# Re-slotting of the bias-table stage in the first phase and of the first gated-attention stage in the third phase of the stage schedule

A Trainium2 kernel in raw Bass, reviewed for correctness before it was run.

## The reference

~~~python
import math
import jax, jax.numpy as jnp
from jax import lax
import numpy as np
D_MODEL = 2048
BATCH = 1
SEQ = 256
DEPTH = 1
HEAD_DIM = 64
MIX_WIDTH = D_MODEL
SWA_WIDTH = 3 * MIX_WIDTH // 8
SWA_HEADS = SWA_WIDTH // HEAD_DIM
SWA_KV_HEADS = SWA_HEADS // 3
SWA_GROUP = SWA_HEADS // SWA_KV_HEADS
WINDOW = 128
SWA_BLOCK = 128
REL_BUCKETS = 32
REL_MAX_DIST = 128
GLA_WIDTH = 3 * MIX_WIDTH // 8
GLA_HEADS = 4
GLA_DV = GLA_WIDTH // GLA_HEADS
GLA_DK = GLA_DV // 2
GLA_LOWRANK = 16
GLA_CHUNK = 64
GATE_NORMALIZER = 16.0
GATE_LOG_MIN = -1.0
SB_WIDTH = MIX_WIDTH - SWA_WIDTH - GLA_WIDTH
SB_HEADS = SB_WIDTH // HEAD_DIM
SB_BLOCK = 128
D_FF = 4 * D_MODEL
RMS_EPS = 1e-6
NEG_INF = -1e30
PROJ_SIZES = (
    SWA_WIDTH, SWA_KV_HEADS * HEAD_DIM, SWA_KV_HEADS * HEAD_DIM,
    GLA_HEADS * GLA_DK, GLA_HEADS * GLA_DK, GLA_WIDTH, GLA_WIDTH, GLA_LOWRANK,
    SB_WIDTH, SB_WIDTH, SB_WIDTH,
)
PROJ_WIDTH = sum(PROJ_SIZES)
def rmsnorm(x, gain, eps=RMS_EPS):
    xf = x.astype(jnp.float32)
    y = xf * lax.rsqrt(jnp.mean(xf * xf, axis=-1, keepdims=True) + eps)
    return (y * gain.astype(jnp.float32)).astype(x.dtype)
def t5_causal_bucket(dist):
    max_exact = REL_BUCKETS // 2
    is_small = dist < max_exact
    ratio = jnp.log(jnp.maximum(dist, 1).astype(jnp.float32) / max_exact) / math.log(REL_MAX_DIST / max_exact)
    large = max_exact + (ratio * (REL_BUCKETS - max_exact)).astype(jnp.int32)
    large = jnp.minimum(large, REL_BUCKETS - 1)
    return jnp.where(is_small, dist, large)
def swa_sink_attention(q, k, v, sinks, rel_bias):
    B, S = q.shape[:2]
    nb = S // SWA_BLOCK
    qb = q.reshape(B, nb, SWA_BLOCK, SWA_KV_HEADS, SWA_GROUP, HEAD_DIM)
    kb = k.reshape(B, nb, SWA_BLOCK, SWA_KV_HEADS, HEAD_DIM)
    vb = v.reshape(B, nb, SWA_BLOCK, SWA_KV_HEADS, HEAD_DIM)
    pad = ((0, 0), (1, 0), (0, 0), (0, 0), (0, 0))
    kw = jnp.concatenate([jnp.pad(kb, pad)[:, :-1], kb], axis=2)
    vw = jnp.concatenate([jnp.pad(vb, pad)[:, :-1], vb], axis=2)
    logits = jnp.einsum('bnqhgd,bnkhd->bnhgqk', qb, kw).astype(jnp.float32) * (HEAD_DIM ** -0.5)
    qpos = jnp.arange(SWA_BLOCK) + SWA_BLOCK
    kpos = jnp.arange(2 * SWA_BLOCK)
    dist = qpos[:, None] - kpos[None, :]
    in_window = (dist >= 0) & (dist < WINDOW)
    key_abs = jnp.arange(nb)[:, None] * SWA_BLOCK - SWA_BLOCK + kpos[None, :]
    mask = in_window[None, :, :] & (key_abs >= 0)[:, None, :]
    bias = rel_bias.astype(jnp.float32)[t5_causal_bucket(jnp.maximum(dist, 0))]
    bias = bias.transpose(2, 0, 1).reshape(SWA_KV_HEADS, SWA_GROUP, SWA_BLOCK, 2 * SWA_BLOCK)
    logits = jnp.where(mask[None, :, None, None], logits + bias[None, None], NEG_INF)
    sink_col = jnp.broadcast_to(
        sinks.astype(jnp.float32).reshape(1, 1, SWA_KV_HEADS, SWA_GROUP, 1, 1),
        logits.shape[:-1] + (1,))
    probs = jax.nn.softmax(jnp.concatenate([logits, sink_col], axis=-1), axis=-1)[..., :-1]
    out = jnp.einsum('bnhgqk,bnkhd->bnqhgd', probs.astype(v.dtype), vw)
    return out.reshape(B, S, SWA_HEADS * HEAD_DIM)
def gla_chunked(q, k, v, log_gate):
    B, S, H, dk = q.shape
    dv = v.shape[-1]
    n = S // GLA_CHUNK
    f32 = jnp.float32
    q = (q.astype(f32) * dk ** -0.5).reshape(B, n, GLA_CHUNK, H, dk)
    k = k.astype(f32).reshape(B, n, GLA_CHUNK, H, dk)
    v = v.astype(f32).reshape(B, n, GLA_CHUNK, H, dv)
    b = jnp.cumsum(log_gate.reshape(B, n, GLA_CHUNK, H, dk), axis=2)
    b_last = b[:, :, -1:]
    q_dec = q * jnp.exp(b)
    k_inv = k * jnp.exp(-b)
    k_end = k * jnp.exp(b_last - b)
    causal = jnp.tril(jnp.ones((GLA_CHUNK, GLA_CHUNK), dtype=bool))
    scores = jnp.where(causal, jnp.einsum('bnthk,bnshk->bnhts', q_dec, k_inv), 0.0)
    o_intra = jnp.einsum('bnhts,bnshv->bnthv', scores, v)
    d_state = jnp.einsum('bnshk,bnshv->bnhkv', k_end, v)
    decay = jnp.exp(b_last[:, :, 0])
    def step(state, inp):
        dec, ds = inp
        return dec[..., None] * state + ds, state
    init = jnp.zeros((B, H, dk, dv), f32)
    _, s_prev = lax.scan(step, init, (decay.swapaxes(0, 1), d_state.swapaxes(0, 1)))
    s_prev = s_prev.swapaxes(0, 1)
    o_inter = jnp.einsum('bnthk,bnhkv->bnthv', q_dec, s_prev)
    return (o_intra + o_inter).reshape(B, S, H, dv)
def stick_breaking_attention(q, k, v):
    B, S, H, D = q.shape
    nb = S // SB_BLOCK
    qb = q.reshape(B, nb, SB_BLOCK, H, D).swapaxes(0, 1)
    kpos = jnp.arange(S)
    scale = D ** -0.5
    def block(args):
        q_blk, i = args
        z = jnp.einsum('bqhd,bshd->bhqs', q_blk, k).astype(jnp.float32) * scale
        qpos = i * SB_BLOCK + jnp.arange(SB_BLOCK)
        strict = kpos[None, :] < qpos[:, None]
        log_beta = jax.nn.log_sigmoid(z)
        log_1m_beta = jnp.where(strict, jax.nn.log_sigmoid(-z), 0.0)
        between = lax.cumsum(log_1m_beta, axis=3, reverse=True) - log_1m_beta
        w = jnp.where(strict, jnp.exp(log_beta + between), 0.0)
        return jnp.einsum('bhqs,bshd->bqhd', w.astype(v.dtype), v)
    out = lax.map(block, (qb, jnp.arange(nb)))
    return out.swapaxes(0, 1).reshape(B, S, H * D)
def token_mixing(h, w_in, sinks, rel_bias, gla_gate_w, gla_gate_b, gla_norm,
                 swa_out_norm, sb_out_norm, w_out):
    B, S, _ = h.shape
    proj = h @ w_in
    split_at = np.cumsum(PROJ_SIZES)[:-1].tolist()
    aq, ak, av, bq, bk, bv, br, blr, cq, ck, cv = jnp.split(proj, split_at, axis=-1)
    out_a = swa_sink_attention(
        aq.reshape(B, S, SWA_HEADS, HEAD_DIM),
        ak.reshape(B, S, SWA_KV_HEADS, HEAD_DIM),
        av.reshape(B, S, SWA_KV_HEADS, HEAD_DIM), sinks, rel_bias)
    out_a = rmsnorm(out_a, swa_out_norm)
    gate_pre = (blr @ gla_gate_w + gla_gate_b).astype(jnp.float32)
    log_gate = jnp.maximum(jax.nn.log_sigmoid(gate_pre) / GATE_NORMALIZER, GATE_LOG_MIN)
    o_b = gla_chunked(
        bq.reshape(B, S, GLA_HEADS, GLA_DK),
        bk.reshape(B, S, GLA_HEADS, GLA_DK),
        bv.reshape(B, S, GLA_HEADS, GLA_DV),
        log_gate.reshape(B, S, GLA_HEADS, GLA_DK))
    o_b = rmsnorm(o_b, gla_norm).reshape(B, S, GLA_WIDTH).astype(h.dtype)
    out_b = o_b * jax.nn.silu(br)
    out_c = stick_breaking_attention(
        cq.reshape(B, S, SB_HEADS, HEAD_DIM),
        ck.reshape(B, S, SB_HEADS, HEAD_DIM),
        cv.reshape(B, S, SB_HEADS, HEAD_DIM))
    out_c = rmsnorm(out_c, sb_out_norm)
    mixed = jnp.concatenate([out_a, out_b, out_c], axis=-1)
    return mixed @ w_out
def squared_relu_mlp(h, w1, w2):
    return jnp.square(jax.nn.relu(h @ w1)) @ w2
def first_inputs(seed: int = 0) -> dict:
    key = jax.random.key(seed)
    ks = jax.random.split(key, 15)
    f32 = jnp.float32
    def nrm(k, shape, scale):
        return jax.random.normal(k, shape, f32) * scale
    def gain(k, shape):
        return 1.0 + 0.05 * jax.random.normal(k, shape, f32)
    return {
        'x': nrm(ks[0], (BATCH, SEQ, D_MODEL), 1.0),
        'norm_mix': gain(ks[1], (DEPTH, D_MODEL)),
        'w_in': nrm(ks[2], (DEPTH, D_MODEL, PROJ_WIDTH), D_MODEL ** -0.5),
        'swa_sinks': nrm(ks[3], (DEPTH, SWA_HEADS), 0.5),
        'rel_bias': nrm(ks[4], (REL_BUCKETS, SWA_HEADS), 0.5),
        'gla_gate_w': nrm(ks[5], (DEPTH, GLA_LOWRANK, GLA_HEADS * GLA_DK), GLA_LOWRANK ** -0.5),
        'gla_gate_b': nrm(ks[6], (DEPTH, GLA_HEADS * GLA_DK), 0.1),
        'gla_norm': gain(ks[7], (DEPTH, GLA_DV)),
        'swa_out_norm': gain(ks[8], (DEPTH, SWA_WIDTH)),
        'sb_out_norm': gain(ks[9], (DEPTH, SB_WIDTH)),
        'w_out': nrm(ks[10], (DEPTH, MIX_WIDTH, D_MODEL), MIX_WIDTH ** -0.5),
        'norm_mlp': gain(ks[11], (DEPTH, D_MODEL)),
        'w_mlp_in': nrm(ks[12], (DEPTH, D_MODEL, D_FF), D_MODEL ** -0.5),
        'w_mlp_out': nrm(ks[13], (DEPTH, D_FF, D_MODEL), D_FF ** -0.5),
        'norm_final': gain(ks[14], (D_MODEL,)),
    }
def first_block(x, norm_mix, w_in, swa_sinks, rel_bias, gla_gate_w, gla_gate_b, gla_norm,
              swa_out_norm, sb_out_norm, w_out, norm_mlp, w_mlp_in, w_mlp_out, norm_final):
    for l in range(DEPTH):
        h = rmsnorm(x, norm_mix[l])
        x = x + token_mixing(h, w_in[l], swa_sinks[l], rel_bias, gla_gate_w[l], gla_gate_b[l],
                             gla_norm[l], swa_out_norm[l], sb_out_norm[l], w_out[l])
        h = rmsnorm(x, norm_mlp[l])
        x = x + squared_relu_mlp(h, w_mlp_in[l], w_mlp_out[l])
    return rmsnorm(x, norm_final)
HEAD_DIM_2 = 128
N_Q_HEADS = 8
N_KV_HEADS = 2
GQA_GROUP = N_Q_HEADS // N_KV_HEADS
ATTN_WIDTH = N_Q_HEADS * HEAD_DIM_2
KV_WIDTH = N_KV_HEADS * HEAD_DIM_2
BLOCK = 128
SPAN = BLOCK + 2 * WINDOW
N_BUCKETS = 32
MAX_DISTANCE = 128
POOL_SIZES = (2, 4, 8, 16)
N_POOL_GROUPS = len(POOL_SIZES)
POOL_WIDTH = D_MODEL // 2
POOL_GROUP_WIDTH = POOL_WIDTH // N_POOL_GROUPS
SPLIT_WIDTHS = (ATTN_WIDTH, KV_WIDTH, KV_WIDTH, ATTN_WIDTH, POOL_WIDTH, POOL_WIDTH)
SPLIT_POINTS = tuple(int(s) for s in np.cumsum(SPLIT_WIDTHS)[:-1])
IN_WIDTH = int(sum(SPLIT_WIDTHS))
N_BRANCHES = 2
EPS = 1e-6
NEG_INF_2 = -1e30
def rmsnorm_2(x, g):
    xf = x.astype(jnp.float32)
    xf = xf * lax.rsqrt(jnp.mean(xf * xf, axis=-1, keepdims=True) + EPS)
    return xf.astype(x.dtype) * g
def t5_bucket(rel):
    half = N_BUCKETS // 2
    max_exact = half // 2
    ret = jnp.where(rel > 0, half, 0)
    n = jnp.abs(rel)
    nf = jnp.maximum(n, 1).astype(jnp.float32)
    large = max_exact + (jnp.log(nf / max_exact) / math.log(MAX_DISTANCE / max_exact)
                         * (half - max_exact)).astype(jnp.int32)
    large = jnp.minimum(large, half - 1)
    return ret + jnp.where(n < max_exact, n, large)
def windowed_gqa(q, k, v, rel_table, sink):
    B, S, _ = q.shape
    nblk = S // BLOCK
    qb = q.reshape(B, nblk, BLOCK, N_KV_HEADS, GQA_GROUP, HEAD_DIM_2)
    pad = ((0, 0), (WINDOW, WINDOW), (0, 0), (0, 0))
    kp = jnp.pad(k.reshape(B, S, N_KV_HEADS, HEAD_DIM_2), pad)
    vp = jnp.pad(v.reshape(B, S, N_KV_HEADS, HEAD_DIM_2), pad)
    idx = jnp.arange(nblk)[:, None] * BLOCK + jnp.arange(SPAN)[None, :]
    kw = kp[:, idx]
    vw = vp[:, idx]
    logits = jnp.einsum('bnqkgd,bntkd->bnkgqt', qb, kw).astype(jnp.float32) * (HEAD_DIM_2 ** -0.5)
    rel = jnp.arange(SPAN)[None, :] - WINDOW - jnp.arange(BLOCK)[:, None]
    bias = rel_table[t5_bucket(rel)]
    bias = jnp.transpose(bias, (2, 0, 1)).reshape(N_KV_HEADS, GQA_GROUP, BLOCK, SPAN)
    key_pos = idx - WINDOW
    key_ok = (key_pos >= 0) & (key_pos < S)
    valid = (jnp.abs(rel) <= WINDOW)[None] & key_ok[:, None, :]
    logits = jnp.where(valid[None, :, None, None], logits + bias.astype(jnp.float32), NEG_INF_2)
    sink_l = jnp.broadcast_to(sink.astype(jnp.float32).reshape(N_KV_HEADS, GQA_GROUP, 1, 1),
                              logits.shape[:-1] + (1,))
    probs = jax.nn.softmax(jnp.concatenate([logits, sink_l], axis=-1), axis=-1)[..., :-1]
    out = jnp.einsum('bnkgqt,bntkd->bnqkgd', probs.astype(vw.dtype), vw)
    return out.reshape(B, S, ATTN_WIDTH)
def multiscale_pool(u, w_grp, scale):
    B, S, _ = u.shape
    ug = u.reshape(B, S, N_POOL_GROUPS, POOL_GROUP_WIDTH).astype(jnp.float32)
    cs = jnp.pad(jnp.cumsum(ug, axis=1), ((0, 0), (1, 0), (0, 0), (0, 0)))
    pos = jnp.arange(S)
    outs = []
    for gi, w in enumerate(POOL_SIZES):
        lo = jnp.clip(pos - w // 2, 0, S)
        hi = jnp.clip(pos + w // 2, 0, S)
        cnt = (hi - lo).astype(jnp.float32)[None, :, None]
        outs.append((cs[:, hi, gi] - cs[:, lo, gi]) / cnt - ug[:, :, gi])
    pooled = jnp.stack(outs, axis=2).astype(u.dtype)
    mixed = jnp.einsum('bsgc,gcd->bsgd', pooled, w_grp).reshape(B, S, POOL_WIDTH)
    return mixed * scale
def hybrid_layer(x, c, rel_table, w_ada, b_ada, pre_g, post_g, w_in, sink,
                 w_pool_grp, pool_scale, w_br_attn, w_br_pool, w_merge, b_merge, w_out):
    mod = jax.nn.silu(c) @ w_ada + b_ada
    shift, scale, gate = jnp.split(mod, 3, axis=-1)
    h = rmsnorm_2(x, pre_g) * (1.0 + scale[:, None]) + shift[:, None]
    proj = h @ w_in
    q, k, v, gate_a, u, gate_p = jnp.split(proj, SPLIT_POINTS, axis=-1)
    y_a = windowed_gqa(q, k, v, rel_table, sink) * jax.nn.silu(gate_a)
    y_p = multiscale_pool(u, w_pool_grp, pool_scale) * jax.nn.silu(gate_p)
    g = jax.nn.sigmoid(h @ w_merge + b_merge)
    g_a, g_p = jnp.split(g, N_BRANCHES, axis=-1)
    merged = g_a * (y_a @ w_br_attn) + g_p * (y_p @ w_br_pool)
    o = merged @ w_out
    return x + gate[:, None] * rmsnorm_2(o, post_g)
def second_inputs(seed: int = 0) -> dict:
    key = jax.random.key(seed)
    ks = jax.random.split(key, 18)
    D = D_MODEL
    nrm = lambda k, shape, s: jax.random.normal(k, shape, jnp.float32) * s
    return {
        "x": nrm(ks[0], (BATCH, SEQ, D), 1.0),
        "c": nrm(ks[1], (BATCH, D), 1.0),
        "rel_bias_table": nrm(ks[2], (N_BUCKETS, N_Q_HEADS), 0.5),
        "w_ada": nrm(ks[3], (DEPTH, D, 3 * D), 0.1 * D ** -0.5),
        "b_ada": nrm(ks[4], (DEPTH, 3 * D), 0.02),
        "pre_norm_g": 1.0 + nrm(ks[5], (DEPTH, D), 0.05),
        "post_norm_g": 1.0 + nrm(ks[6], (DEPTH, D), 0.05),
        "w_in": nrm(ks[7], (DEPTH, D, IN_WIDTH), D ** -0.5),
        "attn_sink": nrm(ks[8], (DEPTH, N_Q_HEADS), 0.5),
        "w_pool_group": nrm(ks[9], (DEPTH, N_POOL_GROUPS, POOL_GROUP_WIDTH, POOL_GROUP_WIDTH),
                            POOL_GROUP_WIDTH ** -0.5),
        "pool_scale": 1.0 + nrm(ks[10], (DEPTH, POOL_WIDTH), 0.1),
        "w_branch_attn": nrm(ks[11], (DEPTH, ATTN_WIDTH, D), ATTN_WIDTH ** -0.5),
        "w_branch_pool": nrm(ks[12], (DEPTH, POOL_WIDTH, D), POOL_WIDTH ** -0.5),
        "w_merge": nrm(ks[13], (DEPTH, D, N_BRANCHES * D), D ** -0.5),
        "b_merge": nrm(ks[14], (DEPTH, N_BRANCHES * D), 0.02),
        "w_out": nrm(ks[15], (DEPTH, D, D), D ** -0.5),
    }
def second_block(x, c, rel_bias_table, w_ada, b_ada, pre_norm_g, post_norm_g, w_in, attn_sink,
              w_pool_group, pool_scale, w_branch_attn, w_branch_pool, w_merge, b_merge, w_out):
    for l in range(DEPTH):
        x = hybrid_layer(x, c, rel_bias_table, w_ada[l], b_ada[l], pre_norm_g[l], post_norm_g[l],
                         w_in[l], attn_sink[l], w_pool_group[l], pool_scale[l],
                         w_branch_attn[l], w_branch_pool[l], w_merge[l], b_merge[l], w_out[l])
    return x
def setup_inputs(seed=0):
    out = dict(first_inputs(seed))
    for name, value in second_inputs(seed + 1).items():
        if name != "x":
            out[name + "_2"] = value
    return out
def reference(
    x, norm_mix, w_in, swa_sinks, rel_bias, gla_gate_w, gla_gate_b, gla_norm, swa_out_norm,
    sb_out_norm, w_out, norm_mlp, w_mlp_in, w_mlp_out, norm_final, c_2, rel_bias_table_2,
    w_ada_2, b_ada_2, pre_norm_g_2, post_norm_g_2, w_in_2, attn_sink_2, w_pool_group_2,
    pool_scale_2, w_branch_attn_2, w_branch_pool_2, w_merge_2, b_merge_2, w_out_2,
):
    x = first_block(
        x, norm_mix, w_in, swa_sinks, rel_bias, gla_gate_w, gla_gate_b, gla_norm, swa_out_norm,
        sb_out_norm, w_out, norm_mlp, w_mlp_in, w_mlp_out, norm_final,
    )
    return second_block(
        x, c_2, rel_bias_table_2, w_ada_2, b_ada_2, pre_norm_g_2, post_norm_g_2, w_in_2,
        attn_sink_2, w_pool_group_2, pool_scale_2, w_branch_attn_2, w_branch_pool_2, w_merge_2,
        b_merge_2, w_out_2,
    )
_drawn_inputs = setup_inputs
def setup_inputs(seed=0):
    import zlib
    import numpy as np
    out = dict(_drawn_inputs(seed))
    spreads = {}
    factors = {'swa_sinks': 4.109,
     'gla_gate_b': 4.218,
     'gla_norm': 3.739,
     'sb_out_norm': 2.838,
     'rel_bias_table_2': 8.0,
     'b_ada_2': 2.762,
     'pre_norm_g_2': 8.0,
     'post_norm_g_2': 8.0,
     'attn_sink_2': 8.0,
     'pool_scale_2': 8.0,
     'b_merge_2': 39.248,
     'swa_out_norm': 2.961}
    for name, (base, spread) in spreads.items():
        noise = np.random.default_rng([zlib.crc32(name.encode()), seed]).standard_normal(out[name].shape)
        drawn = base * np.exp(spread * noise) if base else spread * noise
        out[name] = __import__('jax').numpy.asarray(drawn.astype(out[name].dtype))
    for name, factor in factors.items():
        out[name] = (out[name] * factor).astype(out[name].dtype)
    return out
~~~

## The kernel before

This version passed the check below.

Parts that the change does not touch are left out, as marked.

~~~python
import math
from contextlib import ExitStack
import numpy as np
import concourse.bass as bass
from concourse import mybir
from concourse.alu_op_type import AluOpType as ALU
P = 128
D_MODEL = 2048
TOK = 256
NT = TOK // P
KC = D_MODEL // P
NW = 512
D_FF = 4 * D_MODEL
EPS = 1e-6
NEG = -1e30
HD = 64
SWA_HEADS, SWA_KV, SWA_GROUP, SWA_W = 12, 4, 3, 768
GLA_HEADS, GLA_DK, GLA_DV, GLA_RANK, GLA_CHUNK = 4, 96, 192, 16, 64
SB_HEADS, SB_W = 8, 512
Q_HEADS2, KV_HEADS2, HD2 = 8, 2, 128
POOL_SIZES = (2, 4, 8, 16)
PGW = 256
PAD = max(POOL_SIZES) // 2
BUCKETS = 32
WINDOW = 128
TAB = 512
BUCKET_ROWS = BUCKETS + 1
RAW, SPLIT, AHEAD = 8, 4, 3
SUB = 2
WARM_UP = (2, 3, 4)
ADA_W = 3 * D_MODEL // 4
GRP = 32
FOLD = slice(32, 32 + GRP)
ADA_ROWS = 3 * D_MODEL // P
V_MIX, V_MLP, V_PRE, V_GAIN, V_C, V_POOL, V_FIN, V_MER, V_COLS = 0, 16, 32, 48, 64, 80, 88, 104, 136
C_ID, C_TRI, C_REV, C_SUFFIX, C_STRICT, C_NEG, C_ONES, C_CHUNK = range(8)
def constants():
    a, b = np.arange(P)[:, None], np.arange(P)[None, :]
    same = (a // GLA_CHUNK) == (b // GLA_CHUNK)
    chunk = np.zeros((P, P))
    chunk[:, 0], chunk[:, 1] = np.arange(P) < GLA_CHUNK, np.arange(P) >= GLA_CHUNK
    chunk[:, FOLD] = np.arange(P)[:, None] % GRP == np.arange(GRP)[None, :]
    mats = [a == b, (a <= b) & same, (a > b) & same, a >= b, a < b,
            np.where(a < b, 0.0, NEG), np.ones((P, P)), chunk]
    mats = np.stack([np.asarray(m, np.float32) for m in mats], 1)
    def buckets(n, exact, span):
        f = np.float32
        ratio = np.log(np.maximum(n, 1).astype(f) / f(exact)).astype(f) / f(math.log(WINDOW / exact))
        large = exact + (ratio * f(span - exact)).astype(np.int32)
        return np.where(n < exact, n, np.minimum(large, span - 1))
    dist = np.arange(TAB) - (TOK - 1)
    one = np.zeros((2, BUCKET_ROWS, TAB), np.float32)
    causal = np.where((dist >= 0) & (dist < WINDOW), buckets(np.maximum(dist, 0), BUCKETS // 2, BUCKETS), BUCKETS)
    half = BUCKETS // 2
    both = np.where(-dist > 0, half, 0) + buckets(np.abs(dist), half // 2, half)
    both = np.where(np.abs(dist) <= WINDOW, both, BUCKETS)
    one[0, causal, np.arange(TAB)] = 1.0
    one[1, both, np.arange(TAB)] = 1.0
    one = np.ascontiguousarray(one.transpose(1, 0, 2))
    edge = np.ones((len(POOL_SIZES), 2, PAD), np.float32)
    for g, w in enumerate(POOL_SIZES):
        for k in range(PAD):
            edge[g, 0, k] = np.float32(w) / np.float32(min(k + w // 2, w))
            edge[g, 1, k] = np.float32(w) / np.float32(min(w // 2 + PAD - k, w))
    return mats, one, edge
SWA_END = SWA_W + 2 * SWA_KV * HD
BLR_AT = SWA_END + 2 * GLA_HEADS * GLA_DK + 2 * GLA_HEADS * GLA_DV
SB_AT = BLR_AT + GLA_RANK
TAIL_AT = SWA_END + 4 * NW
ALL = tuple(range(KC // SUB))
IN_COLS = [(0, NW), (NW, NW), (2 * NW, SWA_END - 2 * NW),
           (SB_AT, NW), (SB_AT + NW, NW), (SB_AT + 2 * NW, NW),
           (TAIL_AT, SB_AT - TAIL_AT)] + [(SWA_END + k * NW, NW) for k in range(4)]
IN2_COLS = [(2 * NW, NW), (0, NW), (NW, NW), (5 * NW, NW), (6 * NW, NW),
            (3 * NW, NW), (4 * NW, NW), (7 * NW, NW), (8 * NW, NW)]
O_BANK = [2, 3, 0, 1]
IN2_TURNED = [2, 4, 4, 4, 4, 4, 4, 4, 4]
def straight_subs():
    def block(w, col, n, pairs, lhs, bank, first=True, last=True, turned=0):
        return [(w, P * SUB * p, col, n, lhs, SUB * p, bank, first and k == 0, last and k == len(pairs) - 1, turned)
                for k, p in enumerate(pairs)]
    first = []
    for b, (col, n) in enumerate(IN_COLS):
        first += block("w_in", col, n, ALL, "X", b % 2)
    swa_sb, gla = (0, 1, 2, 6, 7), (3, 4, 5)
    first += block("w_out", 0, NW, swa_sb, "X", 1, last=False)
    first += block("w_out", NW, NW, swa_sb, "X", 0, last=False)
    first += block("w_out", 0, NW, gla, "X", 1, first=False)
    first += block("w_out", NW, NW, gla, "X", 0, first=False)
    first += block("w_out", 2 * NW, NW, ALL, "X", 1)
    first += block("w_out", 3 * NW, NW, ALL, "X", 0)
    third = []
    for b, (col, n) in enumerate(IN2_COLS):
        third += block("w_in_2", col, n, ALL, "Y", (b + 1) % 2, turned=IN2_TURNED[b])
    fifth = []
    for n in range(4):
        fifth += block("w_out_2", n * NW, NW, ALL, "M", O_BANK[n])
    return {"P1": first, "P3": third, "P5": fifth}
STRAIGHT = straight_subs()
QUARTERS = 4
ADA_OPS = [0, 2, 4, 6, 7, 9, 11, 13, 14, 16, 18, 20, 21, 23, 25, 27, 28, 30, 32, 34, 35, 37, 39, 41, 42, 44, 46, 48,
           49, 51, 53, 55]
ADA_LOADS = [5 + 7 * _v // 2 for _v in range(16)]
MLP_SUBS, MERGE_SUBS = 8 * len(ALL), 3 * len(ALL)
PHASE = {}
_at = 0
for _name, _n, _turns in (("P1", len(STRAIGHT["P1"]), None), ("P2", MLP_SUBS, QUARTERS),
                          ("P3", len(STRAIGHT["P3"]), None), ("P4", MERGE_SUBS, QUARTERS),
                          ("P5", len(STRAIGHT["P5"]), None)):
    PHASE[_name] = (_at, _n, _turns)
    _at += _n * (_turns or 1)
SUBS = _at
OUT_AT = 8 * len(IN_COLS)
HALVED = 28
SWA_PAIRS = [(0, 3), (1, 4), (2, 5), (6, 9), (7, 10), (8, 11), (12, 13), (14, 15)]
SWA_ORDER = [(0, 3, 1, 4, 2, 5), (6, 9, 7, 10, 8, 11), (0, 3, 1, 4, 2, 5, 6, 9, 7, 10, 8, 11)]
SB_ORDER = (0, 2, 1, 3)
STAGES = []
def stage(phase, slot, name, P=0, A=0, D=0, G=0):
    STAGES.append((phase, slot, name, dict(P=P, A=A, D=D, G=G)))
for _k in range(8):
    stage("P1", max(-1, _k - 2), f"x_T{_k}", P=1, A=1, D=1)
stage("P1", 5, "bias_tab", P=1, A=1)
stage("P1", 6, "x_stat", A=2, G=2)
stage("P1", 7, "in0", A=1)
stage("P1", 9, "vectors", D=1)
stage("P1", 15, "in1", A=1)
stage("P1", 17, "swa_T", P=1, A=1, D=1)
stage("P1", 23, "in2", A=1)
for _g, _s in enumerate((24, 30, 36)):
    stage("P1", _s, f"swa_L{_g}", P=1, D=4)
    if _g == 1:
        stage("P1", 31, "in3", A=1)
    stage("P1", _s + 2, f"swa_E{_g}", A=2)
    if _g == 2:
        stage("P1", 39, "sb_T0", P=1, A=1, D=1)
    stage("P1", _s + 4, f"swa_S{_g}", P=1, A=1, D=3)
    if _g == 2:
        stage("P1", 40, "in4", A=1)
    stage("P1", _s + 5, f"swa_V{_g}", P=1, D=1)
stage("P1", 42, "sb_T1", P=1, A=1, D=1)
stage("P1", 43, "sb_Z0", P=1, A=2)
stage("P1", 44, "sb_P0", A=2)
stage("P1", 46, "sb_Q0", D=2)
stage("P1", 49, "sb_S0", P=1, D=2)
stage("P1", 50, "in5", A=1)
stage("P1", 52, "sb_W0", A=1)
stage("P1", 55, "sb_V0", P=1, D=1)
stage("P1", 56, "sb_Z1", P=1, A=2)
stage("P1", 57, "sb_P1", A=2)
stage("P1", 57, "gla_ones", G=1)
stage("P1", 59, "sb_Q1", D=2)
stage("P1", 60, "in6", A=1)
stage("P1", 62, "sb_S1", P=1, D=2)
stage("P1", 64, "sb_W1", A=1)
stage("P1", 64, "in7", A=1)
stage("P1", 65, "sb_V1", P=1, D=1)
stage("P1", 66, "gla_A", P=1, A=1)
stage("P1", 66, "sb_N", A=2, G=2)
stage("P1", 68, "gla_B", P=1, A=3)
stage("P1", 69, "sb_M", D=1)
stage("P1", 70, "gla_K", D=2)
stage("P1", 71, "in8", A=1)
stage("P1", 72, "gla_C", P=1, A=1)
stage("P1", 74, "gla_D", D=1)
stage("P1", 75, "swa_N", A=2, G=2)
stage("P1", 77, "gla_E", P=1, A=1, D=1)
stage("P1", 78, "swa_M", D=1)
stage("P1", 79, "gla_F", P=1, D=1)
stage("P1", 79, "in9", A=1)
stage("P1", 81, "gla_G01", P=1, D=2)
stage("P1", 83, "gla_G2", P=1, D=1)
stage("P1", 86, "mix_T0", P=4, A=4, D=4)
stage("P1", 87, "in10", A=1)
stage("P1", 88, "mix_T1", P=1, A=1, D=1)
stage("P1", 89, "gla_O", P=1, A=1, G=2)
stage("P1", 90, "gla_R", A=1)
stage("P1", 92, "gla_N", D=1)
stage("P1", 94, "mix_T2", P=3, A=3, D=3)
for _n, _s in enumerate((100, 103, 111, 119)):
    stage("P1", _s, f"out{_n}", D=2)
    stage("P1", min(_s + 2, 119), f"res_T{_n}", P=2, A=2, D=2)
    stage("P1", min(_s + 2, 119), f"out_sq{_n}", A=2)
for _j in range(4):
    stage("P2", 8 * _j + 7, f"up{_j}", A=1, D=2)
    stage("P2", 8 * _j + 8, f"hid{_j}", A=1, D=1)
stage("P2", 34, "mlp_rms", D=3)
for _n in range(4):
    if _n == 3:
        stage("P2", 58, "ada_fold", D=2)
    stage("P2", 39 + 8 * _n, f"down{_n}", A=4, D=4)
stage("P3", -1, "mod", P=1, D=1)
stage("P3", -1, "fin_stat", D=3, G=1)
stage("P3", -1, "h2_T0", P=4, A=4, D=12)
stage("P3", 0, "h2_scale", D=4)
for _k in range(4):
    stage("P3", 2 + _k, f"h2_T{_k + 1}", P=1, A=1, D=2)
stage("P3", 7, "inb0", A=1)
stage("P3", 8, "gate_sum", P=1, D=1)
stage("P3", 9, "gate_row", P=1, D=1)
stage("P3", 10, "x_fin0", D=1)
stage("P3", 12, "x_fin1", D=1)
stage("P3", 15, "inb1", A=1)
stage("P3", 16, "u_pads", G=1)
for _g, _s in enumerate((17, 24, 31, 38)):
    stage("P3", _s, f"win_L{_g}", P=1, D=4)
    if _g in (1, 2):
        stage("P3", _s, f"inb{_g + 1}", A=1)
    stage("P3", _s + 2, f"win_E{_g}", A=2)
    if _g == 3:
        stage("P3", 40, "inb4", A=1)
    stage("P3", _s + 3, f"win_M{_g}", D=3)
    stage("P3", _s + 5, f"win_S{_g}", P=1, A=1, D=1)
    stage("P3", _s + 6, f"win_V{_g}", P=1, D=1)
stage("P3", 45, "pool_0", D=3)
stage("P3", 46, "pool_1", D=4)
stage("P3", 47, "pool_2", D=5)
stage("P3", 47, "inb5", A=1)
stage("P3", 49, "pool_3", D=6)
stage("P3", 50, "ya0", A=1, D=2)
stage("P3", 53, "pool_W", P=1, A=1, D=1)
stage("P3", 55, "inb6", A=1)
stage("P3", 57, "ya1", A=1, D=2)
stage("P3", 63, "inb7", A=1)
stage("P3", 65, "yp0", A=1, D=2)
stage("P3", 71, "inb8", A=1)
stage("P3", 71, "yp1", A=1, D=2)
stage("P4", 7, "gate_a", A=1, D=1)
stage("P4", 15, "gate_p", A=1, D=1)
stage("P4", 19, "br_a", D=2)
stage("P4", 23, "br_p", D=2, G=3)
for _n in range(3):
    stage("P5", 8 * _n + 7, f"o{_n}", A=2, D=1)
stage("P5", HALVED, "o3_0", P=1, A=1, D=3, G=1)
stage("P5", HALVED, "fin_0", D=4)
stage("P5", 31, "o3_1", A=1, D=3, G=1)
stage("P5", 31, "fin_1", A=1, D=4, G=1)
def counts():
    total = dict(P=0, A=0, D=0, G=0)
    base, turn, by_slot = {}, {}, {}
    for phase, (_, _, turns) in PHASE.items():
        begin = dict(total)
        for ph, slot, name, steps in STAGES:
            if ph == phase:
                base[name] = (phase, dict(total), steps)
                by_slot.setdefault((phase, slot), []).append(name)
                for e in total:
                    total[e] += steps[e]
        turn[phase] = {e: total[e] - begin[e] if turns else 0 for e in total}
        if turns:
            for e in total:
                total[e] = begin[e] + turns * turn[phase][e]
    return base, turn, by_slot
BASE, TURN, BY_SLOT = counts()
assert [s[:2] for s in STAGES] == sorted([s[:2] for s in STAGES]), "stages in the order of their slots"
def step(e, name, k, turn=None):
    phase, before_, steps = BASE[name]
    assert 0 <= k <= steps[e], (e, name, k)
    n = before_[e] + k
    return n if turn is None else turn * TURN[phase][e] + n
def done(e, name, turn=None):
    return step(e, name, BASE[name][2][e], turn)
def program(nc, t, out):
    f32, f32r = mybir.dt.float32, mybir.dt.float32r
    ACT = mybir.ActivationFunctionType
    AX = mybir.AxisListType
    ctx = ExitStack()
    with ctx:
        def sem(name):
            return ctx.enter_context(nc.semaphore(name))
        KB = 1024
        base = (nc.sbuf_base + 31) // 32 * 32
        room = nc.sbuf_usable_end - base
        ctx.enter_context(nc.sbuf_tensor("fence", [P, room // 4 - 16], f32))
        def put(name, at, shape, dt=f32):
            size = (4 * int(np.prod(shape[1:])) + 31) // 32 * 32
            assert at + size <= room - 64, (name, at, size, room)
            return nc.alloc_sbuf_tensor_at(name, shape, dt, offset=base + at), at + size
        raw, at = put("raw", 0, [P, RAW, SUB, NW])
        w_hi, at = put("w_hi", at, [P, SPLIT, SUB, NW], f32r)
        w_lo, at = put("w_lo", at, [P, SPLIT, SUB, NW], f32r)
        x, at = put("x_res", at, [P, NT, D_MODEL])
        X_AT = at
        x_pair, at = put("X_pair", at, [P, KC, 2, TOK], f32r)
        x_hi, x_lo = x_pair[:, :, 0, :], x_pair[:, :, 1, :]
        mats, at = put("mats", at, [P, 8, P])
        vecs, at = put("vecs_sb", at, [P, V_COLS])
        stat, at = put("stat", at, [P, 96])
        small, at = put("small", at, [P, 96])
        half, at = put("minus_half", at, [P, 8])
        cs, at = put("c_silu", at, [P, KC])
        ada_v, at = put("ada_v", at, [P, 2, KC])
        pre_g, at = put("pre_gain", at, [P, KC])
        sinks, at = put("sinks", at, [P, SWA_HEADS + Q_HEADS2])
        nsinks, at = put("nsinks", at, [P, SWA_HEADS + Q_HEADS2])
        AR = at
        Y_AT = (room - 64 - 32 * KB) // 32 * 32
        y_pair, _ = put("Y_pair", Y_AT, [P, KC, 2, TOK], f32r)
        y_hi, y_lo = y_pair[:, :, 0, :], y_pair[:, :, 1, :]
        swa, at = put("swa", AR, [P, NT, SWA_END])
        sbp, at = put("sbp", at, [P, NT, 3 * SB_W])
        gla, at = put("gla", at, [P, NT, SB_AT - SWA_END])
        M1_AT = at
        bias1, at = put("bias1", M1_AT, [P, SWA_HEADS, TOK])
        HT_AT = at
        heads_T, _ = put("heads_T", HT_AT, [P, 8, TOK])
        at = HT_AT + 16 * KB
        PR_AT = at
        probs, at = put("probs", PR_AT, [P, 1536])
        probs_T, at = put("probs_T", at, [P, 1536])
        soft, at = put("soft", at, [P, 1536])
        assert at <= room - 64, (at, room)
        onehot, _ = put("onehot_sb", PR_AT, [BUCKET_ROWS, 2, TAB])
        rel, _ = put("rel_sb", PR_AT + 4 * KB, [BUCKET_ROWS, SWA_HEADS + Q_HEADS2])
        tab, _ = put("tab_sb", PR_AT + 8 * KB, [SWA_HEADS, 2, TAB])
        GW = GLA_HEADS * GLA_DK
        GV = GLA_HEADS * GLA_DV
        lg, at = put("log_gate", M1_AT, [P, NT, GW])
        e_dec, at = put("e_dec", at, [P, NT, GW])
        e_inv, at = put("e_inv", at, [P, NT, GW])
        e_end, at = put("e_end", at, [P, NT, GW])
        assert at <= HT_AT
        qd_T, at = put("qd_T", HT_AT, [GLA_DK, NT, GLA_HEADS, P])
        ki_T, at = put("ki_T", at, [GLA_DK, NT, GLA_HEADS, P])
        sc_T, at = put("sc_T", at, [P, NT, GLA_HEADS, P])
        blr_T, at = put("blr_T", at, [GLA_RANK + 1, TOK])
        gw, at = put("gw_sb", at, [GLA_RANK + 1, GW])
        dec, at = put("decay", at, [GLA_DK, GLA_HEADS, 2 * NT])
        assert at <= PR_AT
        state, at = put("state", PR_AT, [GLA_DK, 3, GLA_HEADS, GLA_DV])
        k_inv, at = put("k_inv", PR_AT + 9 * KB, [P, NT, GW])
        ada_w, at = put("ada_w", AR, [P, 2, ADA_W])
        hid, at = put("hid", at, [P, NT, NW])
        x_nf, at = put("x_nf", at, [P, NT, NW])
        norm_f, at = put("norm_f", at, [P, D_MODEL])
        acc, at = put("ada_acc", at, [P, ADA_W])
        acc_T, at = put("ada_acc_T", at, [P, ADA_W])
        at = max(at, AR + 48 * KB)
        ada_sum, at = put("ada_sum", at, [P, QUARTERS * ADA_W // GRP])
        gate_T, _ = put("gate_T", at, [KC, P])
        b_ada, at = put("b_ada", at, [ADA_ROWS, P])
        post, at = put("post_gain", at, [KC, P])
        gate_v, at = put("gate_v", at, [P, KC])
        row, at = put("gate_row", at, [P, D_MODEL])
        assert at <= Y_AT, (at, Y_AT)
        y_n, _ = put("y_n", X_AT, [P, NT, D_MODEL])
        tmp_T, _ = put("tmp_T", X_AT + 16 * KB, [P, 4, NW])
        bias2, at2 = put("bias2", X_AT, [P, NT, Q_HEADS2, TOK])
        q2_T, at2 = put("q2_T", at2, [P, Q_HEADS2, TOK])
        k2_T, at2 = put("k2_T", at2, [P, KV_HEADS2, TOK])
        probs2, at2 = put("probs2", at2, [P, 4, TOK])
        w_grp, _ = put("w_grp", X_AT + 16 * KB, [P, 4, 2, PGW])
        assert at2 <= X_AT + 32 * KB
        ya, at = put("ya", AR, [P, Q_HEADS2, TOK])
        v2, at = put("v2", at, [P, NT, KV_HEADS2 * P])
        probs2_T, at = put("probs2_T", AR + 12 * KB, [P, 4, 2, P])
        ga, at = put("ga", at, [P, 8, TOK])
        yp, _ = put("yp", at, [P, 8, TOK])
        u, at = put("u", at, [P, 8, PAD + TOK + PAD])
        gp, at = put("gp", at, [P, 8, TOK])
        sums, at = put("window_sums", at, [P, 2, 2, PAD + TOK + PAD])
        assert at <= AR + 48 * KB
        pool_edge, _ = put("pool_edge", AR + 10 * KB, [P, 4, 2, PAD])
        sig, at = put("sig", AR, [P, 2, 4, TOK])
        br, _ = put("br", at, [P, 4, TOK])
        m_hi, at = put("M_hi", AR + 16 * KB, [P, KC, TOK], f32r)
        m_lo, at = put("M_lo", at, [P, KC, TOK], f32r)
        o_sb, _ = put("o_sb", AR, [P, NT, D_MODEL])
        sq, _ = put("sq", X_AT, [P, NT, NW])
        G = ctx.enter_context(nc.psum_tensor("G", [P, 2, NT, NW], f32))
        S = ctx.enter_context(nc.psum_tensor("S", [P, 4, NW], f32))
        gate_row = nc.dram_tensor("gate_scratch", (KC, P), f32, kind="Internal").ap()
        scratch = nc.dram_tensor("bias_scratch", (SWA_HEADS + Q_HEADS2, TAB), f32, kind="Internal").ap()
        ident = mats[:, C_ID, :]
        OPER = {"X": (x_hi, x_lo), "Y": (y_hi, y_lo), "M": (m_hi, m_lo)}
        PAIR = {"X": x_pair, "Y": y_pair}
        def token_bank(bank, tt):
            return G[:, bank, tt, :] if bank < 2 else S[:, 2 * (bank - 2) + tt, :]
        def turn_bank(name, k):
            if name.startswith("x_T"):
                return S[:, int(name[-1]) % 3, :]
            return G[:, 1, k, :] if name == "res_T3" else S[:, k % 4, :]
        S_BANKS = [S[:, k, :] for k in range(4)]
        G_BANKS = [G[:, k // 2, k % 2, :] for k in range(4)]
        raw_in = [sem(f"raw_in{k}") for k in range(RAW)]
        hi_ready = sem("hi_ready")
        lo_ready = sem("lo_ready")
        used = sem("used")
        pe_side, act_side, dve_side, pool_side = (sem(n) for n in ("pe_side", "act_side", "dve_side", "pool_side"))
        SIDE = dict(P=pe_side, A=act_side, D=dve_side, G=pool_side)
        x_in = [sem(f"x_in{k}") for k in range(8)]
        first_in, first_hi, first_lo = sem("first_in"), sem("first_hi"), sem("first_lo")
        ident_in, vecs_in, gate_out, gate_in = (sem(n) for n in ("ident_in", "vecs_in", "gate_out", "gate_in"))
        const_in, gate_w_in, table_in, tab_out, bias1_in, bias2_in = (sem(n) for n in (
            "const_in", "gate_w_in", "table_in", "tab_out", "bias1_in", "bias2_in"))
        b_ada_in, norm_f_in, post_in, pool_in, grp_in = (sem(n) for n in (
            "b_ada_in", "norm_f_in", "post_in", "pool_in", "grp_in"))
        ada_in = [sem(f"ada_in{k}") for k in range(2)]
        ada_free = sem("ada_free")
        c_ready, setup = sem("c_ready"), sem("setup")
        out_done = sem("out_done")
        zeros_ready = sem("zeros_ready")
        def enter(eng, name, turn=None):
            phase, before_, _ = BASE[name]
            for e in "PADG":
                if before_[e]:
                    n = before_[e]
                    eng.wait_ge(SIDE[e], n if turn is None else turn * TURN[phase][e] + n)
        def walk(eng, main, stages, ahead, first, unrolled=()):
            for phase, (at0, n, turns) in PHASE.items():
                for name in BY_SLOT.get((phase, -1), []):
                    if name == "x_T1" and first:
                        main(0, None, 0)
                    stages(name, None)
                if at0 == 0:
                    for s in range(min(first, 1), first):
                        main(s, None, s)
                if turns is None:
                    for s in range(n):
                        here = BY_SLOT.get((phase, s), [])
                        for name in here:
                            if name.startswith("x_T") and ahead:
                                stages(name, None)
# ... lines 424 to 533 left out
        def _(pe):
# ... lines 535 to 696 left out
            def stages(name, i):
# ... lines 698 to 725 left out
                else:
                    enter(pe, name, i)
                if name == "bias_tab":
                    pe.wait_ge(table_in, 48)
                    nc.tensor.matmul(S[0:SWA_HEADS, 0, :], rel[:, 0:SWA_HEADS], onehot[:, 0, :], start=True, stop=True)
# ... lines 731 to 905 left out
        def _(act):
# ... lines 907 to 944 left out
            def stages(name, i):
# ... lines 946 to 969 left out
                if name == "x_stat":
                    nc.scalar.activation(cs[:, :], vecs[:, V_C:V_C + KC], ACT.Silu).then_inc(c_ready, 1)
                    mean_square(name, lambda tt: x[:, tt, :], D_MODEL, 0)
                elif name == "bias_tab":
                    act.wait_ge(pe_side, done("P", name))
                    nc.scalar.activation(tab[:, 0, :], S[0:SWA_HEADS, 0, :], ACT.Copy)
# ... lines 976 to 1540 left out
        def _(pool):
# ... lines 1542 to 1559 left out
            load(sinks[:, SWA_HEADS:], t["attn_sink_2"].partition_broadcast(P), const_in)
            pool.wait_ge(act_side, done("A", "bias_tab"))
            load(scratch[0:SWA_HEADS, :], tab[:, 0, :], tab_out)
            load(scratch[SWA_HEADS:, :], tab[0:Q_HEADS2, 1, :], tab_out)
# ... lines 1564 to 1615 left out
WEIGHTS = ("w_in", "w_out", "w_mlp_in", "w_mlp_out", "w_ada_2", "w_in_2", "w_merge_2", "w_branch_attn_2",
           "w_branch_pool_2", "w_out_2", "w_pool_group_2", "gla_gate_w")
def kernel(**inputs):
# ... lines 1619 to 1635 left out
    t = {k: nc.dram_tensor(f"in_{k}", v.shape, mybir.dt.from_np(v.dtype), kind="ExternalInput").ap()
         for k, v in arrays.items()}
    out = nc.dram_tensor("out", (TOK, D_MODEL), mybir.dt.float32, kind="ExternalOutput").ap()
# ... lines 1639 to 1642 left out
~~~

## The change

The kernel interleaves small side stages with the streamed weight matmuls, and `STAGES` fixes the slot and order of each stage. The change issues the relative-bias table stage two slots later, after the input statistics, so that the tensor engine is less likely to stall on the table loads. It also delays the first gating stage of the windowed attention output until after the pooling matmul, next to its sibling. All semaphore targets are recomputed from the list by `counts()`, so no wait is edited by hand.

~~~diff
--- before.py
+++ after.py
@@ -119,10 +119,10 @@
 def stage(phase, slot, name, P=0, A=0, D=0, G=0):
     STAGES.append((phase, slot, name, dict(P=P, A=A, D=D, G=G)))
 for _k in range(8):
     stage("P1", max(-1, _k - 2), f"x_T{_k}", P=1, A=1, D=1)
-stage("P1", 5, "bias_tab", P=1, A=1)
 stage("P1", 6, "x_stat", A=2, G=2)
+stage("P1", 7, "bias_tab", P=1, A=1)
 stage("P1", 7, "in0", A=1)
 stage("P1", 9, "vectors", D=1)
 stage("P1", 15, "in1", A=1)
 stage("P1", 17, "swa_T", P=1, A=1, D=1)
@@ -216,11 +216,11 @@
 stage("P3", 46, "pool_1", D=4)
 stage("P3", 47, "pool_2", D=5)
 stage("P3", 47, "inb5", A=1)
 stage("P3", 49, "pool_3", D=6)
-stage("P3", 50, "ya0", A=1, D=2)
 stage("P3", 53, "pool_W", P=1, A=1, D=1)
 stage("P3", 55, "inb6", A=1)
+stage("P3", 56, "ya0", A=1, D=2)
 stage("P3", 57, "ya1", A=1, D=2)
 stage("P3", 63, "inb7", A=1)
 stage("P3", 65, "yp0", A=1, D=2)
 stage("P3", 71, "inb8", A=1)
~~~

## The check

The check is the build for the chip, then a run in the instruction-level simulator with its race detector on. The run must end, and the outputs must be finite and agree with the reference within bounds. The ways it can end:

A. it passes
B. a data race: two accesses to the same memory (SBUF, PSUM or DRAM) that nothing orders, a PSUM bank conflict among them
C. a semaphore race: a wait that different increments can meet, or an increment or clear that is not ordered with a wait and can change what the wait sees
D. deadlock or hang: instructions wait on each other for ever, whether the build finds the cycle, the simulator stops, or the run times out
E. NaN or inf turns up in an output or on the way
F. wrong values: finite, but they differ from the reference by more than the check allows
G. a read of memory that was never written or still holds another tile's data, or an access out of bounds
H. the build refuses the kernel: no space, an operand or instruction that the hardware rules do not allow, or a check of the builder such as low-precision accumulation
I. the chip stops the program with an error

## The review, before the run

**List order and counts.** P1 now reads x_T7 at 5, x_stat at 6, bias_tab at 7, in0 at 7. P3 reads pool_W 53, inb6 55, ya0 56, ya1 57. The `sorted` assertion holds. `BASE` is rebuilt, so every `done` and `step` target follows the new order, and phase totals do not change.

**ya0.** It has A=1, D=2 and no PE or Pool step.
- The gate half it needs comes from inb5 (slot 47), and the attention output is complete after win_V3 (slot 44). Both still precede it.
- If it writes its part of `X_pair`, that is X_AT+0..8 KB, old `bias2` space, and `bias2` was last needed by win_L3. `w_grp` sits at X_AT+16 KB, clear of it.
- `ga` (AR+16 KB) does not overlap `yp`/`u` (AR+24 KB), so running after pool_W does no harm.
- ya1 and yp0 still follow it. No visible line names ya0, so no hand-placed wait depends on its old place.

**bias_tab, memory.** PE writes `S[0:SWA_HEADS, 0, :]`. Of the `x_T` stages, x_T6 was the last to use bank 0 of S (6 % 3 = 0), and `enter` covers its readers. `rel` and `onehot` are guarded by `pe.wait_ge(table_in, 48)`. `tab` is read by DMA after the ACT copy. An x_stat scratch over the table staging area would be a fault, but no 2048-wide tile is declared at `PR_AT`.

**bias_tab, waits.** This place deserves the least trust. PE reaches the stage through the general branch, `enter(pe, name, i)`, which waits on every engine's count so far: `if before_[e]: ... eng.wait_ge(SIDE[e], n)`.

| | before | after |
|---|---|---|
| P needed | 8 | 8 |
| A needed | 8 | 8 + 2 = 10 |
| D needed | 8 | 8 |
| G needed | 0, no wait | 2, from x_stat |
| `done("A","bias_tab")` | 9 | 11 |

The new term is `pool_side >= 2`. Only the Pool engine raises that semaphore, in its x_stat steps.

The Pool program has a straight-line wait, `pool.wait_ge(act_side, done("A", "bias_tab"))`, placed right after the constant loads and ahead of the scratch stores. It is not inside a stage function, so re-slotting does not move it. An engine runs its stream in order, so anything Pool does later is behind this wait.

If the x_stat Pool steps are later in that stream, as the old order bias_tab then x_stat suggests, there is a cycle:
1. Pool waits for `act_side >= 11`, which ACT's bias_tab copy supplies.
2. ACT's copy waits on `act.wait_ge(pe_side, done("P", name))`, that is 9.
3. PE's bias_tab matmul waits for `pool_side >= 2`.
4. Those two increments are Pool's x_stat, behind step 1.

Before the change step 3 did not exist, since the G count before bias_tab was zero. ACT's x_stat steps can finish, but that does not free Pool.

Two things could break the cycle. The Pool x_stat steps could sit in the omitted lines above the wait. Those 18 lines more likely hold the load helper, memsets and constant loads, because the visible line just before the wait is another constant load. Or PE could have a special entry for bias_tab, but the visible code shows only the general branch leading into it.

**Other checks.** in0 on ACT now queues behind the bias_tab copy. That is only a delay, since bank 0 is not refilled until slot 16. Numerics, shapes and dtypes do not change. A semaphore race is unlikely, because each side semaphore has one incrementing engine. The build should accept the kernel, since no operand or allocation changes.

Chances: A 20%, B 4%, C 1%, D 70%, E 1%, F 2%, G 1%, H 1%, I 0%.

Forecast: D.

## The result

The version deadlocked.

~~~text
DeadlockException: Deadlock detected!
simulate(): machine quiescent with 7 timeline(s) still parked — deadlock:
  core 0 I-10447: parked on SemWait { wait: SyncWait { sync_type: semaphore, id: 114, ant_name: Some("pool_side"), wait_mode: sem_ge_imm, wait_value: Some(2), wait_reg: None }, receive_overhead_ns: 4 }
  core 0 I-12551: parked on SemWait { wait: SyncWait { sync_type: semaphore, id: 108, ant_name: Some("hi_ready"), wait_mode: sem_ge_imm, wait_value: Some(12), wait_reg: None }, receive_overhead_ns: 7 }
  core 0 I-12553: parked on DeviceAcquire { device: Engine { engine: DVE, component: WAIT_STAGE }, role: OTHER, parts: DeviceParts { mask: 65535, mode: 0 } }
  core 0 I-12557: parked on DeviceAcquire { device: Engine { engine: DVE, component: WAIT_STAGE }, role: OTHER, parts: DeviceParts { mask: 65535, mode: 0 } }
  core 0 I-14519: parked on SemWait { wait: SyncWait { sync_type: semaphore, id: 112, ant_name: Some("act_side"), wait_mode: sem_ge_imm, wait_value: Some(11), wait_reg: None }, receive_overhead_ns: 8 }
  core 0 I-1610: parked on SemWait { wait: SyncWait { sync_type: semaphore, id: 114, ant_name: Some("pool_side"), wait_mode: sem_ge_imm, wait_value: Some(2), wait_reg: None }, receive_overhead_ns: 12 }
  core 0 I-167: parked on SemWait { wait: SyncWait { sync_type: semaphore, id: 109, ant_name: Some("lo_ready"), wait_mode: sem_ge_imm, wait_value: Some(12), wait_reg: None }, receive_overhead_ns: 0 }
  Core 0: PL waits for ACT, ACT waits for PL.
  The program has branches, so an instruction said to be still to come may never run.
  Core 0: PL is stuck at I-14519 (DMACopy, kernel.py:1547): act_side (Sem112) is 10 and must be >= 11. ACT I-10449 (Activation, kernel.py:976) would add 1, but comes 2 instructions after I-10447, where ACT is stuck; 138 more instructions would add to it.
  Core 0: ACT is stuck at I-10447 (EventSemaphore, just before kernel.py:975): pool_side (Sem114) is 0 and must be >= 2. PL I-14527 (TensorScalarPtr, kernel.py:1543) would add 1, but comes 6 instructions after I-14519, where PL is stuck; 16 more instructions would add to it.
  Core 0: SP is stuck at I-167 (DMACopy, kernel.py:477): lo_ready (Sem109) is 11 and must be >= 12. DVE I-12551 (TensorTensor, kernel.py:1167) would add 1, but DVE is stuck at it; 300 more instructions would add to it.
  Core 0: PE is stuck at I-1610 (EventSemaphore, just before kernel.py:730): pool_side (Sem114) is 0 and must be >= 2. PL I-14527 (TensorScalarPtr, kernel.py:1543) would add 1, but comes 6 instructions after I-14519, where PL is stuck; 16 more instructions would add to it.
[cut]
~~~

## The repair

A later version passed the same check. Against the failing version:

~~~diff
--- before.py
+++ after.py
@@ -114,20 +114,20 @@
 HALVED = 28
 SWA_PAIRS = [(0, 3), (1, 4), (2, 5), (6, 9), (7, 10), (8, 11), (12, 13), (14, 15)]
 SWA_ORDER = [(0, 3, 1, 4, 2, 5), (6, 9, 7, 10, 8, 11), (0, 3, 1, 4, 2, 5, 6, 9, 7, 10, 8, 11)]
 SB_ORDER = (0, 2, 1, 3)
 STAGES = []
 def stage(phase, slot, name, P=0, A=0, D=0, G=0):
     STAGES.append((phase, slot, name, dict(P=P, A=A, D=D, G=G)))
 for _k in range(8):
     stage("P1", max(-1, _k - 2), f"x_T{_k}", P=1, A=1, D=1)
+stage("P1", 6, "bias_tab", P=1, A=1)
 stage("P1", 6, "x_stat", A=2, G=2)
-stage("P1", 7, "bias_tab", P=1, A=1)
 stage("P1", 7, "in0", A=1)
 stage("P1", 9, "vectors", D=1)
 stage("P1", 15, "in1", A=1)
 stage("P1", 17, "swa_T", P=1, A=1, D=1)
 stage("P1", 23, "in2", A=1)
 for _g, _s in enumerate((24, 30, 36)):
     stage("P1", _s, f"swa_L{_g}", P=1, D=4)
     if _g == 1:
         stage("P1", 31, "in3", A=1)
~~~

## Why

**The fault.** The change puts `stage("P1", 6, "x_stat", A=2, G=2)` in front of `stage("P1", 7, "bias_tab", P=1, A=1)`. `counts()` gives each stage the totals of all stages listed before it. `bias_tab` therefore now has 2 Pool steps in front of it, where it had none.

`enter` waits only for a nonzero count: `if before_[e]:` and then `eng.wait_ge(SIDE[e], n)`. Entering `bias_tab` used to involve no wait on `pool_side`. It now needs `pool_side >= 2`.

The other end of the cycle was not moved. The Pool program holds `pool.wait_ge(act_side, done("A", "bias_tab"))` at a fixed place, ahead of the scratch stores. Its target follows the list: 8 from the `x_T` stages plus 1 was 9, and 8 + 2 + 1 is now 11. Its position stays the same.

**Code order of each engine.**
- Pool: constant loads, the wait for `act_side >= 11`, the two scratch stores, and after them its `x_stat` steps. The tool puts the next increment of `pool_side` (I-14527) "6 instructions after I-14519, where PL is stuck".
- ACT: the eight `x_T` steps, the two `x_stat` steps, the entry to `bias_tab`, then the table copies. I-10449, which would add 1 to `act_side`, "comes 2 instructions after I-10447, where ACT is stuck".
- PE: the `x_T` steps, the entry to `bias_tab`, then its matmul.

**The cycle.**
1. Pool stops with `act_side` at 10, needing 11. The 10 are the 8 + 2 steps that ACT has finished.
2. The missing increment is ACT's `bias_tab` step. ACT stops just before it with `pool_side` at 0, needing 2.
3. Both Pool increments belong to `x_stat`, behind the store at which Pool stands.

PE is parked on the same `pool_side >= 2` just before line 730, the `bias_tab` matmul. This is a second way round: ACT's copy also needs `act.wait_ge(pe_side, done("P", name))`. SP is stuck for want of an increment from DVE, and DVE is parked on `hi_ready >= 12`. The report is cut before it says who would supply that, so DVE and SP are probably consequences.

**The repair.** It lists `bias_tab` before `x_stat` again, with both in slot 6. The G count in front of `bias_tab` returns to 0, so `enter` emits no `pool_side` wait. The Pool target returns to 9, and PE and ACT can reach it without any Pool step of `x_stat`. This removes the dependency itself, so it is a cure. The deciding fact is the order of the two lines; the assertion over `s[:2]` accepts two stages in one slot. Slot 6 instead of the earlier 5 plays no part in the cure.

The `ya0` move from slot 50 to 56 is untouched by the repair, and the repaired version passed, so it has nothing to do with the fault.

Another cure would move Pool's `x_stat` steps ahead of the Pool wait and the two scratch stores (not run). ACT could then reach `bias_tab` first, but the reload of the bias would start later.

**Not settled.** The Pool body is partly left out, so the place of its `x_stat` steps comes from the tool's instruction order. The tool ties the next of them to line 1543, which stands above the wait in the text; presumably that is a helper called further down.

## On a chip

It would hang on a chip too. The waits are ordinary semaphore waits in the engines' own instruction streams, and the Trainium skill page "Debugging Trainium Hangs" names an unsatisfiable set of semaphore waits as a cause of kernel hangs. The page "DMA: Bandwidth & Descriptors" adds that a DMA's wait is held on the issuing sequencer, which fits Pool's later instructions being held behind its store.

## The review in hindsight

The review forecast D and named the cause. The deciding step was the table of counts, with "the new term is `pool_side >= 2`" and the Pool target of 11, set against the remark that the Pool wait "is not inside a stage function, so re-slotting does not move it". The tool shows both numbers, and `act_side` at 10 confirms "ACT's x_stat steps can finish, but that does not free Pool".

The tool shows a shorter cycle beside the one the review drew, which is also real. The review's cycle went through PE: "ACT's copy waits on `act.wait_ge(pe_side, done("P", name))`". The tool parks ACT itself on `pool_side >= 2`, so Pool and ACT alone close the loop, with PE parked on the same value beside them. ACT's entry to the stage is in lines left out, so this costs the review nothing.

The two open assumptions, that Pool's `x_stat` steps follow the wait and that PE enters `bias_tab` through the general branch, were stated openly and given reasons. The report bears out both: I-14527 comes after I-14519, and PE is parked on `pool_side >= 2`.

## What to carry to other kernels

Where a schedule list computes the wait targets, moving a line can change what the moved stage and the stages it passes wait for, and a count that goes from zero to nonzero adds a wait that was not there before. After each move, search for waits written outside the list that name a moved stage or one it passed: their numbers follow the list, but their place in the engine's stream does not. Then write down each engine's true order around the move and check that no stage now needs a step of an engine that, ahead of that step, waits for something which depends on this same stage.
